# A change to a kernel

A Trainium2 kernel in Tile for eight cores. Each change is traced through the code before it is run; then its result is given, and at the end why.

## The inputs

From the reference program:

~~~python
D_MODEL = 1024
BATCH = 1
SEQ = 512
DEPTH = 1
CHUNK = 64
EPS = 1e-6
A_HEADS = 8
A_KV_HEADS = 2
A_HEAD_DIM = 64
A_GROUP = A_HEADS // A_KV_HEADS
A_WINDOW = 128
A_WINDOW_CHUNKS = A_WINDOW // CHUNK
REL_BUCKETS = 32
REL_MAX_DIST = 128
B_HEADS = 4
B_KEY_DIM = 128
B_VAL_DIM = 128
B_CONV = 4
B_CONV_CH = 2 * B_HEADS * B_KEY_DIM + B_HEADS * B_VAL_DIM
MEM_LEN = 256
X_HEADS = 4
X_HEAD_DIM = 128
N_GROUPS = 4
EXPERTS_PER_GROUP = 8
N_EXPERTS = N_GROUPS * EXPERTS_PER_GROUP
TOP_K_IN_GROUP = 2
D_EXPERT = 256
IN_SIZES = (A_HEADS * A_HEAD_DIM, A_KV_HEADS * A_HEAD_DIM, A_KV_HEADS * A_HEAD_DIM,
            B_HEADS * B_KEY_DIM, B_HEADS * B_KEY_DIM, B_HEADS * B_VAL_DIM, B_HEADS * B_VAL_DIM,
            B_HEADS, B_HEADS, D_MODEL, D_MODEL)
IN_COLS = sum(IN_SIZES)
kernel_name = "hybrid_swa_gdn_hmoe_block"
~~~

The reference program's inputs, by name, type and shape, before any split over the cores:

~~~text
x: bfloat16 [1, 512, 1024]
mem: bfloat16 [1, 256, 1024]
rel_bias_table: bfloat16 [32, 8]
norm_mix_g: bfloat16 [1, 1024]
w_in: bfloat16 [1, 1024, 4872]
a_sink: bfloat16 [1, 8]
b_conv_w: bfloat16 [1, 4, 1536]
b_A_log: bfloat16 [1, 4]
b_dt_bias: bfloat16 [1, 4]
b_norm_g: bfloat16 [1, 128]
w_up_a: bfloat16 [1, 512, 1024]
w_up_b: bfloat16 [1, 512, 1024]
w_out: bfloat16 [1, 1024, 1024]
norm_x_g: bfloat16 [1, 1024]
norm_mem_g: bfloat16 [1, 1024]
w_cq: bfloat16 [1, 1024, 512]
w_ck: bfloat16 [1, 1024, 512]
w_cv: bfloat16 [1, 1024, 512]
w_co: bfloat16 [1, 512, 1024]
norm_ffn_g: bfloat16 [1, 1024]
w_group_router: bfloat16 [1, 1024, 4]
b_group_router: bfloat16 [1, 4]
w_expert_router: bfloat16 [1, 1024, 32]
b_expert_router: bfloat16 [1, 32]
w_exp_gate: bfloat16 [1, 32, 1024, 256]
w_exp_up: bfloat16 [1, 32, 1024, 256]
w_exp_down: bfloat16 [1, 32, 256, 1024]
norm_final_g: bfloat16 [1024]
~~~

## The kernel

This version passes the check below. Parts that the changes do not touch are left out, as marked.

~~~python
import numpy as np
import ml_dtypes
import concourse.bass as bass
from concourse import mybir
BF = mybir.dt.bfloat16
F32 = mybir.dt.float32
AF = mybir.ActivationFunctionType
ALU = mybir.AluOpType
AX = mybir.AxisListType
ALLC = ("core_a", "core_b", "hbm")
GROUPS = [list(range(8))]
NEG = -30000.0
def input_shard_spec():
    return {
        "rel_bias_table": (None, ALLC),
        "a_sink": (None, ALLC),
        "b_A_log": (None, ("core_a", "core_b")),
        "b_dt_bias": (None, ("core_a", "core_b")),
        "w_ck": (None, None, ALLC),
        "w_cv": (None, None, ALLC),
        "w_exp_gate": (None, ALLC, None, None),
        "w_exp_up": (None, ALLC, None, None),
        "w_exp_down": (None, ALLC, None, None),
    }
_THR = [1, 2, 3, 4, 5, 6, 7, 8, 12, 16, 23, 32, 46, 64, 91]
def _bucket(rel):
    n = abs(rel)
    return (16 if rel > 0 else 0) + sum(n >= t for t in _THR)
def _consts():
    i = np.arange(128)
    r, c = i[:, None], i[None, :]
    same = (r // 64) == (c // 64)
    mats = {}
    mats["ident"] = np.eye(128)
    mats["ones"] = np.ones((128, 128))
    mats["U1"] = same & (r <= c)
    mats["SEL"] = same & (r > c)
    ch = np.zeros((128, 2))
    ch[:64, 0] = 1
    ch[64:, 1] = 1
    mats["CH"] = ch
    mats["MS"] = np.where(same & (r > c), 0.0, NEG)
    mats["MIT"] = np.where(same & (r <= c), 0.0, NEG)
    mats["D16"] = (r // 16) == (c // 16)
    mats["B32T"] = ((r // 32) == (c // 32)) & (r // 16 % 2 == 0) & (c // 16 % 2 == 1)
    mats["B64T"] = same & (r // 32 % 2 == 0) & (c // 32 % 2 == 1)
    mats["J"] = np.eye(128)[::-1]
    q = 127 - r
    j = np.arange(256)[None, :]
    kc = (j - 128) // 64
    qc = q // 64
    valid = (kc == qc) | (kc == qc - 1)
    mats["MR"] = np.where(valid, 0.0, NEG)
    oh = np.zeros((128, 384))
    for t in range(383):
        oh[_bucket(t - 255), t] = 1.0
    mats["OH"] = oh
    mats["FOLD"] = (r % 64) == (c % 64)
    mats["TRI"] = (r % 64) < (c % 64)
    mats["IOTA"] = np.tile(np.arange(1, 65)[None, :], (128, 1))
    offs, cols, o = {}, [], 0
    for k, m in mats.items():
        m = np.asarray(m, dtype=np.float32)
        offs[k] = (o, m.shape[1])
        cols.append(m)
        o += m.shape[1]
    return np.concatenate(cols, axis=1).astype(ml_dtypes.bfloat16), offs
def kernel(tc, ins, outs):
    import contextlib
    nc = tc.nc
    V, S, T, P, Y = nc.vector, nc.scalar, nc.tensor, nc.gpsimd, nc.sync
    out = outs[0]
    cnp, coff = _consts()
    cdram = nc.inline_tensor(cnp, name="k_consts")
    pid = nc.sync.partition_id()
    ppid = nc.gpsimd.partition_id()
    ds = bass.ds
    with contextlib.ExitStack() as st:
        pool = st.enter_context(tc.sbuf_pool(name="main", bufs=1))
        work = st.enter_context(tc.sbuf_pool(name="work", bufs=2))
        psum = st.enter_context(tc.psum_pool(name="ps", bufs=4))
        dram = st.enter_context(tc.tile_pool(name="dr", bufs=1, space=bass.MemoryType.DRAM))
        mst = st.enter_context(contextlib.ExitStack())
        cur = [mst.enter_context(tc.sbuf_pool(name="mix", bufs=1))]
        lvp = mst.enter_context(tc.sbuf_pool(name="lvp", bufs=12))
        tmp = mst.enter_context(tc.sbuf_pool(name="tmp", bufs=3))
        SH = {"x0": "s0", "AT": "s0", "x1": "s1", "GLI": "s1", "x2t": "s2", "R": "s2", "x3t": "s3", "kdz": "s3"}
        def tl(shape, dt=BF, name=None):
            return cur[0].tile(shape, dt, name=name, **({"tag": SH[name]} if name in SH else {}))
        def pl(shape, dt=BF, name=None, tag=None):
            return pool.tile(shape, dt, name=name, **({"tag": tag} if tag else {}))
        cnt = [0]
        def ps(shape=(128, 512), dt=F32, tag="a"):
            cnt[0] += 1
            return psum.tile(list(shape), dt, name=f"ps{cnt[0]}", tag=tag, bufs={"a": 4, "b": 2, "c": 2}[tag])
        def bc(ap, shape):
            return ap.to_broadcast(shape)
        x = ins["x"][0]
        xt = [tl([128, 1024], name=n) for n in ("x0", "x1", "x2t", "x3t")]
        cst = pl([128, cnp.shape[1]], name="cst")
        n1 = coff["MS"][0]
        rows = pl([64, 128], name="rows")
        V.memset(rows[:], 0.0)
        Y.dma_start(out=xt[0][:], in_=x[0:128, :])
        S.dma_start(out=cst[:, 0:n1], in_=cdram[:, 0:n1])
        for t in range(1, 4):
            Y.dma_start(out=xt[t][:], in_=x[t * 128:(t + 1) * 128, :])
        P.dma_start(out=rows[0:8, :], in_=ins["norm_mix_g"][0, :].rearrange("(a b) -> a b", b=128))
        phb = ppid // 2
        cw_ = ins["b_conv_w"][0]
        for j in range(3):
            P.dma_start(out=rows[40 + 4 * j:44 + 4 * j, :], in_=cw_[:, ds(phb * 128 + 512 * j, 128)])
        scl = tl([128, 4], name="scl")
        P.dma_start(out=scl[:, 1:2], in_=ins["b_A_log"][0, :].partition_broadcast(128))
        P.dma_start(out=scl[:, 2:3], in_=ins["b_dt_bias"][0, :].partition_broadcast(128))
        S.dma_start(out=cst[:, n1:], in_=cdram[:, n1:])
        def C(n, lo=0, hi=None):
            o, w = coff[n]
            hi = w if hi is None else hi
            return cst[:, o + lo:o + hi]
        ident = C("ident")
        hb = pid // 2
        win = ins["w_in"][0].rearrange("(k p) n -> p k n", p=128)
        wtm = tl([128, 8, 66], name="wtm")
        wk = tl([128, 8, 128], name="wk")
        wq = tl([128, 8, 128], name="wq")
        wv = tl([128, 8, 128], name="wv")
        wz = tl([128, 8, 128], name="wz")
        wsq = tl([128, 8, 64], name="wsq")
        wsk = tl([128, 8, 64], name="wsk")
        wg = tl([128, 8, 2, 128], name="wg")
        Y.dma_start(out=wtm[:, :, 64:65], in_=win[:, :, ds(hb + 2816, 1)])
        Y.dma_start(out=wtm[:, :, 65:66], in_=win[:, :, ds(hb + 2820, 1)])
        Y.dma_start(out=wtm[:, :, 0:64], in_=win[:, :, ds((pid // 4) * 64 + 640, 64)])
        Y.dma_start(out=wk[:], in_=win[:, :, ds(hb * 128 + 1280, 128)])
        Y.dma_start(out=wq[:], in_=win[:, :, ds(hb * 128 + 768, 128)])
        Y.dma_start(out=wv[:], in_=win[:, :, ds(hb * 128 + 1792, 128)])
        Y.dma_start(out=wsq[:], in_=win[:, :, ds(pid * 64, 64)])
        Y.dma_start(out=wsk[:], in_=win[:, :, ds((pid // 4) * 64 + 512, 64)])
        Y.dma_start(out=wz[:], in_=win[:, :, ds(hb * 128 + 2304, 128)])
# ... lines 141 to 143 left out
        P.dma_start(out=tabl[:], in_=ins["rel_bias_table"][:, :])
        P.dma_start(out=scl[:, 0:1], in_=ins["a_sink"][0, :].partition_broadcast(128))
        for i, n in ((1, "norm_x_g"), (2, "norm_mem_g"), (3, "norm_ffn_g")):
            P.dma_start(out=rows[i * 8:(i + 1) * 8, :], in_=ins[n][0, :].rearrange("(a b) -> a b", b=128))
        P.dma_start(out=rows[32:40, :], in_=ins["norm_final_g"][:].rearrange("(a b) -> a b", b=128))
        P.dma_start(out=rows[52:53, :], in_=ins["b_norm_g"][:, :])
# ... lines 150 to 179 left out
        for e in range(4):
            Y.dma_start(out=weg[:, e], in_=ins["w_exp_gate"][0, e].rearrange("(k p) n -> p k n", p=128))
        def const(val, name, p=128):
            t_ = pl([p, 1], F32, name=name)
            V.memset(t_[:], val)
            return t_
# ... lines 186 to 192 left out
        for i in range(14):
            T.matmul(pw[:], wz0[:, 0:128], wz0[:], start=True, stop=True)
        def gains(lo, hi, name):
            pt = ps([128, 64], BF, tag="b")
            T.transpose(pt[:], rows[:], ident[0:64, 0:64])
            c_ = pl([128, 64], F32, name=name)
            V.tensor_copy(c_[:, lo:hi], pt[:, lo:hi])
            return c_
# ... lines 201 to 204 left out
        def newton_rsqrt(dst, xv, n, scale, add, nm):
            v = work.tile([128, 8], F32, name="nv" + nm, tag="nv")
            V.tensor_scalar(v[:, 0:n], xv, scale, add, ALU.mult, ALU.add)
            y = work.tile([128, 8], F32, name="ny" + nm, tag="ny")
            t_ = work.tile([128, 8], F32, name="nt" + nm, tag="nt")
# ... lines 210 to 212 left out
            for it in range(3):
                V.tensor_tensor(t_[:, 0:n], y[:, 0:n], y[:, 0:n], ALU.mult)
                V.scalar_tensor_tensor(t_[:, 0:n], t_[:, 0:n], -0.5, v[:, 0:n], ALU.mult, ALU.mult)
                V.scalar_tensor_tensor(y[:, 0:n] if it < 2 else dst, t_[:, 0:n], 1.5, y[:, 0:n], ALU.add, ALU.mult)
            return v
        cg = gains(0, 8, "cg")
        def hnorm(src, t, dst, rs, g, tag):
            h = work.tile([128, 1024], BF, name="h", tag="h")
            V.tensor_scalar(h[:], src[:], rs, None, ALU.mult)
            pp = ps([128, 8, 128], BF, tag=tag)
            for k in range(8):
                T.transpose(pp[:, k, :], h[:, k * 128:(k + 1) * 128], ident)
            V.tensor_tensor(dst, pp[:], bc(g.unsqueeze(2), [128, 8, 128]), ALU.mult)
        def ssq(src, col, eng):
            junk = work.tile([128, 1024], BF, name="junk", tag="junk")
            if eng == "S":
                S.activation(junk[:], src[:], AF.Square, accum_out=ssx[:, col:col + 1])
            else:
                V.tensor_tensor_reduce(junk[:], src[:], src[:], 1.0, 0.0, ALU.mult, ALU.add, ssx[:, col:col + 1])
        for t in range(4):
            ssq(xt[t], t, "S" if t != 1 else "V")
            lnv = work.tile([128, 1], F32, name="lnv")
            S.activation(lnv[:], ssx[:, t:t + 1], AF.Ln, bias=eps[:], scale=1.0 / 1024)
# ... lines 236 to 241 left out
        for j in (1, 0, 2):
            P.tensor_tensor(dcv[:, j], bc(ident.unsqueeze(1), [128, 4, 128]),
                            bc(cols[:, 40 + 4 * j:44 + 4 * j].unsqueeze(2), [128, 4, 128]), ALU.mult)
        eA = tl([128, 1], F32, name="eA")
        S.activation(eA[:], scf[:, 1:2], AF.Exp)
        neA = tl([128, 1], F32, name="neA")
        V.tensor_scalar(neA[:], eA[:], -1.0, None, ALU.mult)
        def proj(w, tag, m=128):
            p_ = ps([m, 512], tag=tag)
            for k in range(8):
                T.matmul(p_[:], w(k), hT[:, k, :], start=(k == 0), stop=(k == 7))
            return p_
# ... lines 254 to 259 left out
        mab = tl([128, 4], F32, name="mab")
        V.tensor_single_scalar(mab[:], xa[:], 0.0, ALU.max)
        nab = tl([128, 4], F32, name="nab")
        V.scalar_tensor_tensor(nab[:], mab[:], -2.0, xa[:], ALU.mult, ALU.add)
# ... lines 264 to 266 left out
        NS = mybir.DependencyInfo(mybir.DependencyClass.NoSync, mybir.DependencyReason.DATA)
        def after(i, j):
            tc.add_manual_dep(i.ins, j.ins.name, NS, reason="act table order")
            return i
# ... lines 271 to 280 left out
        for nm, w, ci in (("k", wk, 1), ("q", wq, 0), ("v", wv, 2)):
# ... lines 282 to 284 left out
            if nm == "q":
                V.tensor_copy(raw[:, 4:516], p_[:])
            else:
                S.copy(raw[:, 4:516], p_[:])
            pc = ps(tag="a")
            for i in range(4):
                T.matmul(pc[:], dcv[:, ci, i, :], raw[:, 1 + i:513 + i], start=(i == 0), stop=(i == 3))
            th = tmp.tile([128, 512], BF, name=f"th{nm}", tag="t")
# ... lines 293 to 297 left out
        GU = tl([128, 4, 128], name="GU")
        GS = tl([128, 4, 128], name="GS")
# ... lines 300 to 312 left out
        pD = ps([128, 4, 128], tag="c")
        T.matmul(pD[:], C("U1"), GS[:], start=True, stop=False)
        T.matmul(pD[:], ident, bc(C("MS").unsqueeze(1), [128, 4, 128]), start=False, stop=True)
        dec = tl([128, 4, 128], name="dec")
        after(S.activation(dec[:], pD[:], AF.Exp), tblA)
        pDT = ps([128, 4, 128], tag="c")
        T.matmul(pDT[:], C("SEL"), GU[:], start=True, stop=False)
        T.matmul(pDT[:], ident, bc(C("MIT").unsqueeze(1), [128, 4, 128]), start=False, stop=True)
        decT = tl([128, 4, 128], name="decT")
        after(S.activation(decT[:], pDT[:], AF.Exp), tblA)
# ... lines 323 to 326 left out
        sqk = tmp.tile([128, 512], BF, name="sqk", tag="t")
# ... lines 328 to 350 left out
        for t in range(4):
            T.transpose(pLT[:, t, :], Lf[:, t, :], ident)
        def bm(n):
            return bc(C(n).unsqueeze(1), [128, 4, 128])
        N1 = tl([128, 4, 128], name="N1")
        V.tensor_tensor(N1[:], Lf[:], bm("D16"), ALU.mult)
        N1T = tl([128, 4, 128], name="N1T")
        V.tensor_tensor(N1T[:], pLT[:], bm("D16"), ALU.mult)
        def mm4(l, r):
            p_ = ps([128, 4, 128])
            for t in range(4):
                T.matmul(p_[:, t, :], l[:, t, :], r[:, t, :], start=True, stop=True)
            return p_
        def lv(nm):
            return lvp.tile([128, 4, 128], BF, name=nm, tag="lv")
        def evac(p_, nm, eng):
            d = lv(nm)
            if eng == "S":
                S.copy(d[:], p_[:])
            else:
                V.tensor_copy(d[:], p_[:])
            return d
        def evadd(p_, a, nm):
            d = lv(nm)
            V.tensor_tensor(d[:], p_[:], a[:], ALU.add)
            return d
# ... lines 377 to 379 left out
        N2T = evac(mm4(N1, N1T), "N2T", "V")
        P.tensor_tensor(X1[:], N1[:], bm("ident"), ALU.add)
        P.tensor_tensor(Y1[:], N1T[:], bm("ident"), ALU.add)
        LTs = tl([128, 4, 128], name="LTs")
        S.copy(LTs[:], pLT[:])
        N4 = evac(mm4(N2T, N2), "N4", "S")
        N4T = evac(mm4(N2, N2T), "N4T", "S")
# ... lines 387 to 411 left out
        GLI = tl([128, 8, 128], name="GLI")
        P.tensor_tensor(GLI[:], bc(ident.unsqueeze(1), [128, 8, 128]), bc(gcols[:, 8:16].unsqueeze(2), [128, 8, 128]), ALU.mult)
        R = tl([128, 4, 256], name="R")
        kdz = tl([128, 4, 2, 128], name="kdz")
        pk = ps([128, 4, 128], BF, tag="c")
        for t in range(4):
            T.transpose(pk[:, t, :], kT[:, t * 128:(t + 1) * 128], ident)
        pv = ps([128, 4, 128], BF, tag="c")
        for t in range(4):
            T.transpose(pv[:, t, :], vT[:, t * 128:(t + 1) * 128], ident)
        ktm = tl([128, 4, 128], name="ktm")
        S.copy(ktm[:], pk[:])
        vtm = tl([128, 4, 128], name="vtm")
        S.copy(vtm[:], pv[:])
        P.tensor_tensor(R[:, :, 0:128], vtm[:], bc(crv[:].unsqueeze(2), [128, 4, 128]), ALU.mult)
        P.tensor_tensor(R[:, :, 128:256], ktm[:], bc(crk[:].unsqueeze(2), [128, 4, 128]), ALU.mult)
        for j in range(2):
            P.tensor_tensor(kdz[:, :, j, :], ktm[:], bc(kds[:, :, j:j + 1], [128, 4, 128]), ALU.mult)
        qg = tl([128, 512], name="qg")
        P.tensor_tensor(qg[:], qT[:], gamB[:], ALU.mult)
# ... lines 432 to 441 left out
        p_ = proj(lambda k: wsq[:, k, :], "b", 64)
        aq = tl([64, 512], name="aq")
        S.activation(aq[:], p_[:], AF.Copy, scale=0.125)
        p_ = proj(lambda k: wsk[:, k, :], "b", 64)
# ... lines 446 to 451 left out
        bdr = dram.tile([1, 384], BF, name="bdr")
# ... lines 453 to 457 left out
        p_ = proj(lambda k: wz[:, k, :], "b")
        thz = tmp.tile([128, 512], BF, name="thz", tag="t")
        after(S.activation(thz[:], p_[:], AF.Tanh, scale=0.5), tblA)
        zz = tmp.tile([128, 512], BF, name="zz", tag="t")
# ... lines 462 to 468 left out
        for g in range(2):
            p_ = proj(lambda k: wg[:, k, g, :], "b")
            tg = tmp.tile([128, 512], BF, name="tg", tag="t")
# ... lines 472 to 483 left out
        PT_ = tl([128, 4, 2, 128], name="PT_")
        pya = ps([64, 512], tag="b")
        pes = tl([128, 4, 256], name="pes")
        for hf in range(2):
            p_ = ps([128, 2, 256], tag="c")
            for i in range(2):
                t = 2 * hf + i
                lo = 128 if t == 0 else 0
                T.matmul(p_[:, i, lo:], C("J"), rev[:, lo:], start=True, stop=False)
                T.matmul(p_[:, i, lo:], aq[:, t * 128:(t + 1) * 128], ak[:, t * 128 - 128 + lo:(t + 1) * 128], start=False, stop=True)
                V.reduce_max(mx[:, t:t + 1], p_[:, i, lo:], axis=AX.X)
            hs = slice(2 * hf, 2 * hf + 2)
            V.tensor_scalar(nmx[:, hs], mx[:, hs], scf[:, 0:1], -1.0, ALU.max, ALU.mult)
            for i in range(2):
                t = 2 * hf + i
                lo = 128 if t == 0 else 0
                after(S.activation(pes[:, t, lo:], p_[:, i, lo:], AF.Exp, bias=nmx[:, t:t + 1], accum_out=sm[:, t:t + 1]), tblA)
        V.tensor_scalar(es[:], nmx[:], scf[:, 0:1], None, ALU.add)
# ... lines 502 to 504 left out
        for t in range(4):
            lo = 128 if t == 0 else 0
            V.tensor_scalar(pes[:, t, lo:], pes[:, t, lo:], sm[:, t:t + 1], None, ALU.mult)
            i0 = 1 if t == 0 else 0
            ptp = ps([128, 2, 128], BF, tag="c")
            for i in range(i0, 2):
                T.transpose(ptp[:, i, :], pes[:, t, i * 128:(i + 1) * 128], ident)
            S.copy(PT_[:, t, i0:, :], ptp[:, i0:, :])
            for i in range(i0, 2):
                T.matmul(pya[:, t * 128:(t + 1) * 128], av[:, t - 1 + i, :], PT_[:, t, i, :], start=(i == i0), stop=(i == 1))
        senda = tl([64, 512], name="senda")
        S.copy(senda[:], pya[:])
        recva = pl([64, 8, 64], name="recva")
        with tc.collective(replica_groups=GROUPS, shared_outs=[recva[:]], sems=1) as cc:
# ... lines 519 to 531 left out
        AT = tl([128, 8, 128], name="AT")
        for hf in range(2):
            p_ = ps([128, 2, 256])
            for i in range(2):
                t = hf * 2 + i
                T.matmul(p_[:, i, :], wn[:, t, :], kdz[:, t].rearrange("p a b -> p (a b)"), start=True, stop=False)
                T.matmul(p_[:, i, :], ident, GLI[:, 2 * t:2 * t + 2, :].rearrange("p a b -> p (a b)"), start=False, stop=True)
            (S.copy if hf == 0 else V.tensor_copy)(AT[:, hf * 4:hf * 4 + 4, :].rearrange("p a b -> p (a b)"),
                                                   p_[:].rearrange("p a b -> p (a b)"))
        CT = tl([128, 4, 128], name="CT")
        p_ = ps([128, 4, 128])
        for t in range(4):
            T.matmul(p_[:, t, :], wn[:, t, :], aqkT[:, t, :], start=True, stop=False)
            T.matmul(p_[:, t, :], ident, qg[:, t * 128:(t + 1) * 128], start=False, stop=True)
        S.copy(CT[:], p_[:])
        Sn = [None]
        for n in range(7):
            p_ = ps([128, 128], tag="a")
            t, j = n // 2, n % 2
            T.matmul(p_[:], kdz[:, t, j, :], u0[:, t, :], start=True, stop=(n == 0))
            if n > 0:
                T.matmul(p_[:], AT[:, n, :], Sn[n][:], start=False, stop=True)
            s_ = tl([128, 128], name=f"S{n + 1}")
            V.tensor_copy(s_[:], p_[:])
# ... lines 556 to 561 left out
        for hf in range(2):
            cs_ = slice(hf * 256, hf * 256 + 256)
            po = ps([128, 256], tag="c")
            for tt in range(2):
                t = hf * 2 + tt
                T.matmul(po[:, tt * 128:(tt + 1) * 128], u0[:, t, :], aqkT[:, t, :], start=True, stop=False, skip_group_check=True)
                for j in range(2):
                    n = 2 * t + j
                    if n > 0:
                        T.matmul(po[:, (2 * tt + j) * 64:(2 * tt + j + 1) * 64], Sn[n][:], CT[:, t, j * 64:(j + 1) * 64], start=False, stop=True, skip_group_check=True)
            osq = tmp.tile([128, 256], BF, name="osq", tag="t")
            S.activation(osq[:], po[:], AF.Square)
            pn = ps([128, 256], tag="b")
            T.matmul(pn[:], C("ones"), sqq[:, cs_], start=True, stop=False)
            T.matmul(pn[:], C("ones"), osq[:], start=False, stop=True)
            lno = tmp.tile([128, 256], F32, name="lno", tag="t4")
            after(S.activation(lno[:], pn[:], AF.Ln, bias=epso[:], scale=1.0 / 128), tblB)
            ro = tmp.tile([128, 256], BF, name="ro", tag="t")
            after(S.activation(ro[:], lno[:], AF.Exp, scale=-0.5), tblB)
            oz = tmp.tile([128, 256], BF, name="oz", tag="t")
            V.tensor_tensor(oz[:], po[:], zg[:, cs_], ALU.mult)
            V.tensor_tensor(sendb[:, cs_], oz[:], ro[:], ALU.mult)
        with tc.collective(replica_groups=GROUPS, shared_outs=[recvb[:]], sems=1) as cc:
            inc = cc.remote_dma_broadcast_einops(recvb[:], sendb[:], remote_sem=cc.sems[0], rearrange="R p (S t) -> S p R t")
            cc.wait_inc(cc.sems[0], inc, acquire=[recvb[:]])
        mT = tl([128, 8, 256], name="mT")
        for t in range(2):
            ssq(memt[t], 4 + t, "V")
        newton_rsqrt(rsx[:, 4:6], ssx[:, 4:6], 2, 1.0 / 1024, 1e-6, "m")
        for t in range(2):
            hnorm(memt[t], t, mT[:, :, t * 128:(t + 1) * 128], rsx[:, 4 + t:5 + t], cols[:, 16:24], "b")
        kvs = tl([64, 256], name="kvs")
        p_ = ps([64, 256], tag="b")
        for k in range(8):
            T.matmul(p_[:], wck[:, k, :], mT[:, k, :], start=(k == 0), stop=(k == 7))
        V.tensor_copy(kvs[:], p_[:])
        p_ = ps([128, 2, 64], tag="b")
        for t in range(2):
            for k in range(8):
                T.matmul(p_[:, t, :], mT[:, k, t * 128:(t + 1) * 128], wcv[:, k, :], start=(k == 0), stop=(k == 7))
        vvs = tl([128, 2, 64], name="vvs")
        V.tensor_copy(vvs[:], p_[:])
        kg = dram.tile([8, 64, 256], BF, name="kg")
        vrec = pl([128, 2, 8, 64], name="vrec")
        with tc.collective(replica_groups=GROUPS, shared_outs=[kg[:], vrec[:]], sems=2) as cc:
            i1 = cc.remote_dma_broadcast_einops(kg[:], kvs[:], remote_sem=cc.sems[0], repeat="R p f -> S R p f")
            i2 = cc.remote_dma_broadcast_einops(vrec[:], vvs[:], remote_sem=cc.sems[1], repeat="R p i f -> S p i R f")
            cc.wait_inc(cc.sems[0], i1, acquire=[kg[:]])
            cc.wait_inc(cc.sems[1], i2, acquire=[vrec[:]])
        KT = pl([128, 4, 256], name="KT")
        P.dma_start(out=KT[:], in_=kg[:].rearrange("(h r) p f -> (r p) h f", r=2))
        xTo = pl([128, 8, 64], name="xTo")
        p_ = ps([128, 4, 128], BF, tag="b")
        for i in range(4):
            T.transpose(p_[:, i, :], xo[:, i * 128:(i + 1) * 128], ident)
        V.tensor_copy(xTo[:].rearrange("p (h i) t -> p i h t", h=2), p_[:].rearrange("p i (h t) -> p i h t", h=2))
        wrf = pl([128, 8, 36], F32, name="wrf")
        V.tensor_tensor(wrf[:], wr[:], bc(cols[:, 24:32].unsqueeze(2), [128, 8, 36]), ALU.mult)
        pA = ps([128, 8, 64], tag="b")
        for m in range(8):
            for r in range(8):
                T.matmul(pA[:, m, :], wupa[:, r, m * 128:(m + 1) * 128], recva[:, r, :], start=(r == 0), stop=(r == 7))
        ma = pl([128, 8, 64], name="ma")
        V.tensor_tensor(ma[:], pA[:], recvG[:, 0], ALU.mult)
        xoP = pl([128, 512], name="xoP")
        P.tensor_copy(xoP[:], xo[:])
        mst.close()
        cur[0] = st.enter_context(tc.sbuf_pool(name="late", bufs=1, reuse_waits="tile"))
        weu = tl([128, 4, 8, 256], name="weu")
        wed = tl([128, 4, 2, 1024], name="wed")
        for e in range(4):
            Y.dma_start(out=weu[:, e], in_=ins["w_exp_up"][0, e].rearrange("(k p) n -> p k n", p=128))
        for e in range(4):
            Y.dma_start(out=wed[:, e], in_=ins["w_exp_down"][0, e].rearrange("(k p) n -> p k n", p=128))
        mg = tl([128, 8, 64], name="mg")
        mb = tl([128, 8, 64], name="mb")
        for hf in range(2):
            ms = slice(hf * 4, hf * 4 + 4)
            pB = ps([128, 4, 64], tag="a")
            for m in range(4):
                for h in range(4):
                    T.matmul(pB[:, m, :], wupb[:, h, (hf * 4 + m) * 128:(hf * 4 + m + 1) * 128], recvb[:, 2 * h, :], start=(h == 0), stop=(h == 3))
            V.tensor_tensor(mb[:, ms], pB[:], recvG[:, 1, ms], ALU.mult)
            V.tensor_tensor(mg[:, ms], mb[:, ms], ma[:, ms], ALU.add)
        x1 = tl([128, 8, 64], F32, name="x1")
        p_ = ps([128, 8, 64], tag="a")
        for m in range(8):
            for k in range(8):
                T.matmul(p_[:, m, :], wout[:, k, m * 128:(m + 1) * 128], mg[:, k, :], start=(k == 0), stop=(k == 7))
        V.tensor_tensor(x1[:], p_[:], xTo[:], ALU.add)
        sq = tl([128, 8, 64], name="sq1")
        S.activation(sq[:], x1[:], AF.Square)
        xg = tl([128, 8, 64], name="xg1")
        V.tensor_tensor(xg[:], x1[:], bc(cols[:, 8:16].unsqueeze(2), [128, 8, 64]), ALU.mult)
        pn = ps([128, 64], tag="b")
        for k in range(8):
            T.matmul(pn[:], C("ones"), sq[:, k, :], start=(k == 0), stop=(k == 7))
        ln1 = tl([128, 64], F32, name="ln1")
        after(S.activation(ln1[:], pn[:], AF.Ln, bias=epsc[:], scale=128.0 / 1024), tblB)
        rs1 = tl([128, 64], F32, name="rs1")
        after(S.activation(rs1[:], ln1[:], AF.Exp, scale=-0.5), tblB)
        p_ = ps([128, 4, 64], tag="a")
        for m in range(4):
            for k in range(8):
                T.matmul(p_[:, m, :], wcq[:, k, m * 128:(m + 1) * 128], xg[:, k, :], start=(k == 0), stop=(k == 7))
        cq = tl([128, 4, 64], name="cq")
        V.tensor_tensor(cq[:], p_[:], bc(rs1[:].unsqueeze(1), [128, 4, 64]), ALU.mult)
        px = ps([128, 512], tag="c")
        T.matmul(px[:], ident, xoP[:], start=True, stop=False, skip_group_check=True)
        psc = ps([128, 2, 256], tag="a")
        for h in range(4):
            T.matmul(psc[(h // 2) * 64:(h // 2) * 64 + 64, h % 2, :], cq[:, h, :], KT[:, h, :], start=True, stop=True)
        for h in range(2):
            for k in range(8):
                T.matmul(px[h * 64:(h + 1) * 64, :], mg[:, k, :], wout[:, k, h * 512:(h + 1) * 512], start=False, stop=False, skip_group_check=True)
        cm = tl([128, 2], F32, name="cm")
        V.tensor_reduce(cm[:], psc[:], AX.X, ALU.max, negate=True)
        csm = tl([128, 2], F32, name="csm")
        ce = tl([128, 2, 256], name="ce")
        for h in range(2):
            after(S.activation(ce[:, h, :], psc[:, h, :], AF.Exp, bias=cm[:, h:h + 1], accum_out=csm[:, h:h + 1]), tblB)
        V.reciprocal(csm[:], csm[:])
        for h in range(2):
            V.tensor_scalar(ce[:, h, :], ce[:, h, :], csm[:, h:h + 1], None, ALU.mult)
        p_ = ps([128, 2, 2, 128], BF, tag="a")
        for h in range(2):
            for i in range(2):
                T.transpose(p_[:, h, i, :], ce[:, h, i * 128:(i + 1) * 128], ident)
        cT = tl([128, 2, 2, 128], name="cT")
        V.tensor_copy(cT[:], p_[:])
        p_ = ps([128, 4, 64], tag="a")
        for h in range(4):
            for i in range(2):
                T.matmul(p_[:, h, :], vrec[:, i, 2 * h:2 * h + 2, :].rearrange("p a b -> p (a b)"), cT[:, h % 2, i, (h // 2) * 64:(h // 2) * 64 + 64], start=(i == 0), stop=(i == 1))
        co = tl([128, 4, 64], name="co")
        V.tensor_copy(co[:], p_[:])
        p2 = ps([128, 8, 64], tag="a")
        for m in range(8):
            for k in range(4):
                T.matmul(p2[:, m, :], wco[:, k, m * 128:(m + 1) * 128], co[:, k, :], start=(k == 0), stop=(k == 3))
        for h in range(2):
            for k in range(4):
                T.matmul(px[h * 64:(h + 1) * 64, :], co[:, k, :], wco[:, k, h * 512:(h + 1) * 512], start=False, stop=(k == 3), skip_group_check=True)
        x2 = tl([128, 8, 64], F32, name="x2")
        V.tensor_tensor(x2[:], p2[:], x1[:], ALU.add)
        ss2 = tl([128, 1], F32, name="ss2")
        sqj = tl([128, 512], name="sqj")
# ... lines 709 to 716 left out
        after(S.activation(rs2[:], ln2[:], AF.Exp, scale=-0.5), tblB)
        h3 = tl([128, 512], name="h3")
        V.scalar_tensor_tensor(h3[:], px[:], rs2[:], gF[:], ALU.mult, ALU.mult)
        p_ = ps([64, 36], tag="a")
        for k in range(8):
# ... lines 722 to 724 left out
        ngm = tl([64, 1], F32, name="ngm")
        V.tensor_reduce(ngm[:], lg[:, 0:4], AX.X, ALU.max, negate=True)
        ge = tl([64, 4], F32, name="ge")
        gsum = tl([64, 1], F32, name="gsum")
        after(S.activation(ge[:], lg[:, 0:4], AF.Exp, bias=ngm[:], accum_out=gsum[:]), tblB)
        mk = tl([64, 4], F32, name="mk")
        V.tensor_scalar(mk[:], lg[:, 0:4], ngm[:], 0.0, ALU.add, ALU.is_lt)
        el = tl([64, 4, 8], F32, name="el")
        V.scalar_tensor_tensor(el[:], bc(mk[:].unsqueeze(2), [64, 4, 8]), -1e30, lg[:, 4:36].rearrange("p (a b) -> p a b", a=4), ALU.mult, ALU.add)
        elf = el[:].rearrange("p a b -> p (a b)")
        m8 = tl([64, 8], F32, name="m8")
        V.max(m8[:], elf)
        nm0 = tl([64, 1], F32, name="nm0")
        V.tensor_scalar(nm0[:], m8[:, 0:1], -1.0, None, ALU.mult)
        ex = tl([64, 32], F32, name="ex")
        after(S.activation(ex[:], elf, AF.Exp, bias=nm0[:]), tblB)
        e2 = tl([64, 1], F32, name="e2")
        lastB = after(S.activation(e2[:], m8[:, 1:2], AF.Exp, bias=nm0[:]), tblB)
        dn = tl([64, 1], F32, name="dn")
        V.scalar_tensor_tensor(dn[:], e2[:], 1.0, gsum[:], ALU.add, ALU.mult)
        V.reciprocal(dn[:], dn[:])
        sel = tl([64, 32], F32, name="sel")
        V.tensor_scalar(sel[:], elf, m8[:, 1:2], dn[:], ALU.is_ge, ALU.mult)
        cb = tl([64, 32], name="cb")
        V.tensor_tensor(cb[:], sel[:], ex[:], ALU.mult)
        tblC = after(S.preload_act_table_set("exp_and_others"), lastB)
        recv2 = tl([128, 8, 512], name="recv2")
        recvc = tl([128, 8, 4], name="recvc")
        with tc.collective(replica_groups=GROUPS, shared_outs=[recv2[:], recvc[:]], sems=2) as cc:
            i1 = cc.remote_dma_broadcast_einops(recv2[:], h3[:], remote_sem=cc.sems[0], repeat="R p f -> S p R f")
            i2 = 0
            for h in range(2):
                i2 += cc.remote_dma_broadcast_einops(recvc[h * 64:(h + 1) * 64], cb[:], remote_sem=cc.sems[1], rearrange="R p (S e) -> S p R e")
            cc.wait_inc(cc.sems[0], i1, acquire=[recv2[:]])
            cc.wait_inc(cc.sems[1], i2, acquire=[recvc[:]])
        mask = tl([128, 8, 4], name="mask")
        V.tensor_single_scalar(mask[:], recvc[:], 0.0, ALU.is_gt)
        pp = ps([128, 9, 4], tag="b")
        T.matmul(pp[:, 0:8, :], C("TRI")[0:64, :], mask[0:64], start=True, stop=False, skip_group_check=True)
        for r in range(8):
            T.matmul(pp[:, r + 1:, :], C("ones")[0:64, :], bc(mask[0:64, r:r + 1, :], [64, 8 - r, 4]), start=False, stop=(r == 7), skip_group_check=True)
        pos = tl([128, 8, 4], name="pos")
        V.scalar_tensor_tensor(pos[:], pp[:, 0:8, :], 1.0, mask[:], ALU.add, ALU.mult)
        posf = tl([128, 8, 4], F32, name="posf")
        most = tl([128, 1], I32, name="most")
        Pm = tl([128, 8, 4, 64], name="Pm")
        GT = tl([128, 8, 256], name="GT")
        cws = tl([128, 2], F32, name="cws")
        PTT = tl([128, 2, 512], name="PTT")
        Yb = tl([128, 2, 1024], name="Yb")
        hid = tl([128, 4, 2, 64], name="hid")
        the = [tl([128, 2, 128], name=f"the{j}") for j in range(2)]
        a1 = [tl([128, 2, 128], F32, name=f"a1{j}") for j in range(2)]
        part = tl([128, 8, 512], name="part")
        recv3 = tl([128, 8, 8, 64], name="recv3")
        tanhC = []
        def experts(first):
            for r in range(8):
                V.tensor_tensor(Pm[:, r], bc(C("IOTA").unsqueeze(1), [128, 4, 64]), bc(pos[:, r].unsqueeze(2), [128, 4, 64]), ALU.is_equal)
            if first:
                V.scalar_tensor_tensor(posf[:], pp[:, 0:8, :], 1.0, mask[:], ALU.add, ALU.mult)
                V.tensor_reduce(most[:], pp[:, 8, :], AX.X, ALU.max)
            pg = [ps([128, 2, 256], tag="a") for _ in range(4)]
            for r in range(8):
                for m in range(4):
                    for h in range(2):
                        hs = slice(h * 64, (h + 1) * 64)
                        T.matmul(pg[2 * h + m // 2][:, m % 2, :], recv2[hs, r, m * 128:(m + 1) * 128], Pm[hs, r].rearrange("p a b -> p (a b)"),
                                 start=(r == 0 and m % 2 == 0), stop=(r == 7), skip_group_check=True)
            for i in range(4):
                (S.copy if i % 2 == 0 else V.tensor_copy)(GT[:, 2 * i:2 * i + 2, :], pg[i][:])
            pcw = ps([128, 2, 4], tag="b")
            for j in range(2):
                for r in range(8):
                    T.matmul(pcw[:, j, :], Pm[0:64, r, 2 * j:2 * j + 2, :].rearrange("p a b -> p (a b)"), recvc[0:64, r, :], start=(r == 0), stop=(r == 7))
            pcf = pcw[:].rearrange("p a b -> p (a b)")
            V.tensor_scalar(cws[0:64, :], pcf[0:64, 0:7:6], 0.5, None, ALU.mult)
            V.tensor_scalar(cws[64:128, :], pcf[64:128, 1:8:6], 0.5, None, ALU.mult)
            ptt = ps([128, 2, 512], BF, tag="c")
            for j in range(2):
                for r in range(8):
                    T.transpose(ptt[:, j, r * 64:(r + 1) * 64], Pm[0:64, r, 2 * j:2 * j + 2, :].rearrange("p a b -> p (a b)"), ident[0:64, 0:64])
            S.copy(PTT[:], ptt[:])
            for j in range(2):
                pe_ = ps([128, 2, 4, 64], tag="b")
                for e2_ in range(2):
                    e = 2 * j + e2_
                    for m in range(4):
                        w = weg if m < 2 else weu
                        for k in range(8):
                            T.matmul(pe_[:, e2_, m, :], w[:, e, k, (m % 2) * 128:(m % 2 + 1) * 128], GT[:, k, e * 64:(e + 1) * 64], start=(k == 0), stop=(k == 7))
                gv = pe_[:, :, 0:2, :].rearrange("p e m s -> p e (m s)")
                uv = pe_[:, :, 2:4, :].rearrange("p e m s -> p e (m s)")
                th_i = S.activation(the[j][:], gv, AF.Tanh, scale=0.5)
                if first:
                    tanhC.append(after(th_i, tblC))
                V.scalar_tensor_tensor(a1[j][:], the[j][:], 1.0, gv, ALU.add, ALU.mult)
                V.tensor_tensor(hid[:, 2 * j:2 * j + 2].rearrange("p e m s -> p e (m s)"), a1[j][:], uv, ALU.mult)
                for c in range(2):
                    py = ps([128, 512], tag="a")
                    for e2_ in range(2):
                        e = 2 * j + e2_
                        for f in range(2):
                            T.matmul(py[e2_ * 64:(e2_ + 1) * 64, :], hid[:, e, f, :], wed[:, e, f, c * 512:(c + 1) * 512], start=(f == 0), stop=(f == 1), skip_group_check=True)
                    if c == 0:
                        S.activation(Yb[:, j, c * 512:(c + 1) * 512], py[:], AF.Copy, scale=cws[:, j:j + 1])
                    else:
                        V.tensor_scalar(Yb[:, j, c * 512:(c + 1) * 512], py[:], cws[:, j:j + 1], None, ALU.mult)
            for m in range(8):
                p_ = ps([128, 512], tag="a")
                for j in range(2):
                    T.matmul(p_[:], Yb[:, j, m * 128:(m + 1) * 128], PTT[:, j, :], start=(j == 0), stop=(j == 1))
                if not first:
                    V.tensor_tensor(part[:, m, :], p_[:], part[:, m, :], ALU.add)
                else:
                    (S.copy if m % 2 == 0 else V.tensor_copy)(part[:, m, :], p_[:])
        experts(True)
        nmost = nc.values_load(most[0:1, 0:1], min_val=0, max_val=512)
        with tc.If(nmost > 64):
            with tc.For_i(0, (nmost - 1) // 64):
                V.tensor_scalar(posf[:], posf[:], -64.0, None, ALU.add)
                V.tensor_copy(pos[:], posf[:])
                experts(False)
        tblD = S.preload_act_table_set("natural_log_exp_and_others")
        with tc.collective(replica_groups=GROUPS, shared_outs=[recv3[:]], sems=1) as cc:
            tot = 0
            for m in range(8):
                tot += cc.remote_dma_broadcast_einops(recv3[:, :, m, :], part[:, m, :], remote_sem=cc.sems[0], rearrange="R p (S t) -> S p R t")
            cc.wait_inc(cc.sems[0], tot, acquire=[recv3[:]])
        p_ = ps([128, 8, 64], tag="c")
        for r in range(8):
            T.matmul(p_[:], ident, recv3[:, r], start=(r == 0), stop=(r == 7))
        x3 = tl([128, 8, 64], F32, name="x3")
        V.tensor_tensor(x3[:], p_[:], x2[:], ALU.add)
        sq3 = tl([128, 8, 64], name="sq3")
        S.activation(sq3[:], x3[:], AF.Square)
        xg3 = tl([128, 8, 64], F32, name="xg3")
        V.tensor_tensor(xg3[:], x3[:], bc(cols[:, 32:40].unsqueeze(2), [128, 8, 64]), ALU.mult)
        pn = ps([128, 64], tag="b")
        for k in range(8):
            T.matmul(pn[:], C("ones"), sq3[:, k, :], start=(k == 0), stop=(k == 7))
        ln3 = tl([128, 64], F32, name="ln3")
        after(S.activation(ln3[:], pn[:], AF.Ln, bias=eps[:], scale=1.0 / 1024), tblD)
        rs3 = tl([128, 64], F32, name="rs3")
        after(S.activation(rs3[:], ln3[:], AF.Exp, scale=-0.5), tblD)
        yT = tl([128, 8, 64], name="yT")
        V.tensor_tensor(yT[:], xg3[:], bc(rs3[:].unsqueeze(1), [128, 8, 64]), ALU.mult)
        pt = ps([128, 512], BF, tag="c")
        for k in range(8):
            h = k // 4
            T.transpose(pt[h * 64:(h + 1) * 64, (k % 4) * 128:(k % 4 + 1) * 128], yT[:, k, :], ident)
        yo = tl([128, 512], name="yo")
        V.tensor_copy(yo[:], pt[:])
        recv4 = tl([128, 8, 512], name="recv4")
        with tc.collective(replica_groups=GROUPS, shared_outs=[recv4[:]], sems=1) as cc:
            inc = cc.remote_dma_broadcast_einops(recv4[:], yo[:], remote_sem=cc.sems[0], repeat="R p f -> S p R f")
            cc.wait_inc(cc.sems[0], inc, acquire=[recv4[:]])
        for h in range(2):
            (Y if h == 0 else S).dma_start(out=out[0].rearrange("(r p) (h f) -> h p r f", p=64, h=2)[h], in_=recv4[h * 64:(h + 1) * 64])
~~~

## The check

Each version is built for the chip and then run in the instruction-level simulator with its race detector on. The run must end, and the outputs must be finite and agree with the reference within bounds. A version can fail by a data race, a semaphore race, a deadlock, NaN or inf, wrong values, a read of memory that it has not written, or a refusal by the build. The simulator fills memory that was never written with NaN and refuses most reads of bytes that still belong to an earlier tile. Tile gives a tile its slot at its first write; tiles of one tag take their slots in the order in which the code first writes them, while other ready work may be reordered; a deadlock over slots is found when the kernel is built.

## Change 1, to the kernel above

~~~diff
--- before.py
+++ after.py
@@ -84,7 +84,8 @@
         cur = [mst.enter_context(tc.sbuf_pool(name="mix", bufs=1))]
         lvp = mst.enter_context(tc.sbuf_pool(name="lvp", bufs=12))
         tmp = mst.enter_context(tc.sbuf_pool(name="tmp", bufs=3))
-        SH = {"x0": "s0", "AT": "s0", "x1": "s1", "GLI": "s1", "x2t": "s2", "R": "s2", "x3t": "s3", "kdz": "s3"}
+        SH = {"x0": "s0", "AT": "s0", "x1": "s1", "GLI": "s1", "x2t": "s2", "R": "s2", "x3t": "s3", "kdz": "s3",
+              "xa1": "v0", "x3": "v0", "sq1": "v1", "sq3": "v1", "xg1": "v2", "yT": "v2", "h3": "v3", "yo": "v3"}
         def tl(shape, dt=BF, name=None):
             return cur[0].tile(shape, dt, name=name, **({"tag": SH[name]} if name in SH else {}))
         def pl(shape, dt=BF, name=None, tag=None):
@@ -627,6 +628,8 @@
         P.tensor_copy(xoP[:], xo[:])
         mst.close()
         cur[0] = st.enter_context(tc.sbuf_pool(name="late", bufs=1, reuse_waits="tile"))
+        xtra = tl([128, 8, 512], name="xtra")
+        P.memset(xtra[:], 0.0)
         weu = tl([128, 4, 8, 256], name="weu")
         wed = tl([128, 4, 2, 1024], name="wed")
         for e in range(4):
@@ -643,7 +646,7 @@
                     T.matmul(pB[:, m, :], wupb[:, h, (hf * 4 + m) * 128:(hf * 4 + m + 1) * 128], recvb[:, 2 * h, :], start=(h == 0), stop=(h == 3))
             V.tensor_tensor(mb[:, ms], pB[:], recvG[:, 1, ms], ALU.mult)
             V.tensor_tensor(mg[:, ms], mb[:, ms], ma[:, ms], ALU.add)
-        x1 = tl([128, 8, 64], F32, name="x1")
+        x1 = tl([128, 8, 64], F32, name="xa1")
         p_ = ps([128, 8, 64], tag="a")
         for m in range(8):
             for k in range(8):
@@ -778,12 +781,12 @@
         part = tl([128, 8, 512], name="part")
         recv3 = tl([128, 8, 8, 64], name="recv3")
         tanhC = []
-        def experts(first):
+        pos2 = tl([128, 8, 4], name="pos2")
+        Pm2 = part[:, :, 0:256].rearrange("p r (e s) -> p r e s", e=4)
+        def slots(Pm, pos):
             for r in range(8):
                 V.tensor_tensor(Pm[:, r], bc(C("IOTA").unsqueeze(1), [128, 4, 64]), bc(pos[:, r].unsqueeze(2), [128, 4, 64]), ALU.is_equal)
-            if first:
-                V.scalar_tensor_tensor(posf[:], pp[:, 0:8, :], 1.0, mask[:], ALU.add, ALU.mult)
-                V.tensor_reduce(most[:], pp[:, 8, :], AX.X, ALU.max)
+        def experts(first, Pm):
             pg = [ps([128, 2, 256], tag="a") for _ in range(4)]
             for r in range(8):
                 for m in range(4):
@@ -832,19 +835,25 @@
                         V.tensor_scalar(Yb[:, j, c * 512:(c + 1) * 512], py[:], cws[:, j:j + 1], None, ALU.mult)
             for m in range(8):
                 p_ = ps([128, 512], tag="a")
+                onS = first and m % 3 == 2
                 for j in range(2):
-                    T.matmul(p_[:], Yb[:, j, m * 128:(m + 1) * 128], PTT[:, j, :], start=(j == 0), stop=(j == 1))
-                if not first:
-                    V.tensor_tensor(part[:, m, :], p_[:], part[:, m, :], ALU.add)
+                    T.matmul(p_[:], Yb[:, j, m * 128:(m + 1) * 128], PTT[:, j, :], start=(j == 0), stop=(j == 1 and not onS))
+                if onS:
+                    T.matmul(p_[:], ident, xtra[:, m, :], start=False, stop=True)
+                    S.copy(part[:, m, :], p_[:])
                 else:
-                    (S.copy if m % 2 == 0 else V.tensor_copy)(part[:, m, :], p_[:])
-        experts(True)
+                    V.tensor_tensor((part if first else xtra)[:, m, :], p_[:], xtra[:, m, :], ALU.add)
+        V.tensor_reduce(most[:], pp[:, 8, :], AX.X, ALU.max)
+        slots(Pm, pos)
+        V.scalar_tensor_tensor(posf[:], pp[:, 0:8, :], 1.0, mask[:], ALU.add, ALU.mult)
         nmost = nc.values_load(most[0:1, 0:1], min_val=0, max_val=512)
         with tc.If(nmost > 64):
             with tc.For_i(0, (nmost - 1) // 64):
                 V.tensor_scalar(posf[:], posf[:], -64.0, None, ALU.add)
-                V.tensor_copy(pos[:], posf[:])
-                experts(False)
+                V.tensor_copy(pos2[:], posf[:])
+                slots(Pm2, pos2)
+                experts(False, Pm2)
+        experts(True, Pm)
         tblD = S.preload_act_table_set("natural_log_exp_and_others")
         with tc.collective(replica_groups=GROUPS, shared_outs=[recv3[:]], sems=1) as cc:
             tot = 0
~~~

### Trace

1. The hunks in order.
 - `SH` gains four pairs: `xa1`/`x3` on v0, `sq1`/`sq3` on v1, `xg1`/`yT` on v2, `h3`/`yo` on v3.
 - The late pool gains `xtra`, bf16 [128, 8, 512], with a `P.memset`.
 - The late `x1` is renamed `xa1`, so it leaves tag s1.
 - `pos2` and the view `Pm2` of `part[:, :, 0:256]` are new. `slots` is split out of `experts`, which takes `Pm` as a parameter.
 - The last loop of `experts` now adds `xtra`, through PE for m = 2, 5 or through V otherwise. The overflow loop writes `xtra`.
 - `experts(True, Pm)` moves behind the `If`. `most` and `posf` are computed before it.

2. Pair v0. Both tiles are F32 [128, 8, 64], 2048 bytes. Does anything read `x1` after `x3` is written? Its readers are `sq`, `xg` and `V.tensor_tensor(x2[:], p2[:], x1[:], ALU.add)`. `x3` is written by `V.tensor_tensor(x3[:], p_[:], x2[:], ALU.add)`, which needs `x2` itself. The order is a data chain, so one slot cannot close a cycle.

3. Pairs v1 and v2, each bf16, 1024 bytes. `sq1` is read by the ones-matmuls into `pn`, whose result leads through `rs1` to `cq` and everything later. `xg1` is read by the `wcq` matmuls that feed `cq`. `sq3` and `yT` derive from `x3`. The earlier tile's readers precede the later tile's first write.

4. Pair v3. `h3` is the source of the `recv2` broadcast; `yo` is written from `pt` at the end. Could `yo` overwrite `h3` while it is being sent? Tile's release of `h3` depends on all accessors, the send included, and the send needs nothing that `yo` produces. The printed code releases other send sources in the same way: `kvs` and `vvs` go back at `mst.close()` and their bytes are reused. The left-out lines 709 to 716 come before `h3`, and 722 to 724 may read it, still far ahead of `yo`.

5. Space. `xtra` adds 8·512·2 = 8192 bytes and `pos2` 64 bytes. Sharing saves 2048 + 1024 + 1024 + 1024 = 5120. Net growth is 3136 bytes before padding. The main pool is partly left out, so a total cannot be formed.

6. `xtra` initial value. Who writes it before the first read? `P.memset(xtra[:], 0.0)` covers all 8·512 elements, in SBUF, which GpSimd may write. As a late tile it waits for the mix tiles that held its bytes. Their accessors are all coded before `mst.close()`, and none needs a later P instruction, so P is not locked. Memset on V or S is not needed.

7. `Pm2`. `part[:, :, 0:256]` has row step 512; splitting 256 as (4, 64) gives [128, 8, 4, 64] with steps 512, 64, 1. `Pm2[:, r]` is [128, 4, 64], which is what `slots` writes. For r = 0 it covers elements 0 to 255, for r = 4 it covers 2048 to 2303, for r = 7 it covers 3584 to 3839 of 4096: in bounds. `Pm[hs, r].rearrange("p a b -> p (a b)")` merges, since 64·1 equals the step of `e`. The slice `2 * j:2 * j + 2` merges to 128 likewise.

8. Does an overflow pass destroy live `part` data? In `experts(False, Pm2)` the destination is `(part if first else xtra)`, hence `xtra`; `part` holds only the one-hot. Trip 1 writes `Pm2` on V, T reads it for `pg`, `pcw`, `ptt`; trip 2 rewrites it after the loop's back edge. Afterwards `experts(True, Pm)` writes all of `part[:, m, :]`, m = 0..7, so the one-hot never reaches the send. The write after read on `part` goes through tracked accesses of one tile.

9. Values. Before the `If`, `slots(Pm, pos)` builds slots 1 to 64 and `posf` is the fp32 position. With nmost = 130 there are (130 − 1)//64 = 2 trips: 65..128 becomes 1..64, then 129..130 becomes 1..2. An unselected entry goes 0, −64, −128 and matches no IOTA value. `pos2` is separate, so `pos` and `Pm` survive for the main pass. With nmost = 64 there are none, and `xtra` stays 0.

10. Final sum. For m = 0, 1, 3, 4, 6, 7 V adds one PSUM operand and one SBUF operand, legal by the Trainium skill's PSUM page, which limits VectorE to one PSUM tensor input. For m = 2 and m = 5 `onS` holds: matmul j = 0 has start True, j = 1 has stop `True and not True` = False, then `T.matmul(p_[:], ident, xtra[:, m, :], start=False, stop=True)` adds identity times `xtra`. Operands are bf16, output 512 fp32, one bank. For `first=False` `onS` is False, and j = 1 closes the group. Each m gets `xtra` exactly once.

11. PSUM slots. `pp` has tag b with 2 bufs. Its last reads are `most` and `posf`, both now before `values_load`, so it is free when the loop asks for `pcw` and `pe_`. All other psum tiles of a trip are released inside the trip. `experts` allocates the same numbers per tag as before.

12. Activation tables. `tblD` has no `after` and no `If` now stands between it and the Tanh of `experts(True)`. Could it be hoisted ahead of them? Possibly; but the Trainium skill's ScalarE page says a back-end pass puts a load before every activation that needs one, so that would cost time rather than values. `after(th_i, tblC)` now crosses the `If`; it points backward in the program and closes no cycle.

13. First writes inside the conditional. `GT`, `cws`, `PTT`, `Yb`, `hid`, `the`, `a1` and `part` are now first written inside `If`/`For_i`, and rewritten outside. If the branch is skipped, does the main pass read anything unwritten? `GT` is filled by four copies of two blocks, `cws` by both halves, `PTT` whole, `Yb` for j, c in {0, 1}, `hid` for both j: each before its reader in `experts(True)`. `pos2` is read only within the loop. What remains is whether slot waits of the late pool placed at such a first write also hold on the skipped path. The control-flow block is scheduled as a discrete unit and `nmost` depends on `most`, `recvc` and so on the whole attention phase; no printed line shows the waits lost.

14. Per-core control. `nmost` may differ by core, but the loop contains no collective, so no core waits on another inside it.

15. Weighing. The shared tags follow data chains, the arithmetic is complete on both paths, and operands are legal. The riskiest new access is `Pm2` in `part`, closed by the full rewrite of `part[:, m, :]` after the `If`. Residual doubt lies with the tiles that get their slot inside the conditional and with the unsummed space. The forecast is a pass.

Verdict before the run: it passes the check (chance of passing: 70 in 100).

### Result

The version passed the check.

## Why change 1 passed

A near version deadlocked:

~~~text
concourse.bass_interp.DeadlockException: Deadlock detected!
Tile ps94_1595 (needed by I-1481, BassTileLoopBlock from kernel.py::849) is waiting for a slot of tag 'b' of pool 'ps' (bufs=2); only 1 of that tag's slots is held (by ps89_1430), but this control-flow block can't start until as many are free as its body uses.
If the tiles on a line above must be live at the same time, raise bufs= for their tag or give some of them another tag.
Core 0, ins I-1824, InstTensorScalarPtr from kernel.py::854 deadlocked waiting for instruction I-1520, InstTensorTensor from kernel.py::786 to complete in instruction I-1824
[cut]
~~~

From that version to this one:

~~~diff
--- before.py
+++ after.py
@@ -782,8 +782,10 @@
         recv3 = tl([128, 8, 8, 64], name="recv3")
         tanhC = []
-        def slots():
+        pos2 = tl([128, 8, 4], name="pos2")
+        Pm2 = part[:, :, 0:256].rearrange("p r (e s) -> p r e s", e=4)
+        def slots(Pm, pos):
             for r in range(8):
                 V.tensor_tensor(Pm[:, r], bc(C("IOTA").unsqueeze(1), [128, 4, 64]), bc(pos[:, r].unsqueeze(2), [128, 4, 64]), ALU.is_equal)
-        def experts(first):
+        def experts(first, Pm):
             pg = [ps([128, 2, 256], tag="a") for _ in range(4)]
             for r in range(8):
@@ -843,16 +845,14 @@
                     V.tensor_tensor((part if first else xtra)[:, m, :], p_[:], xtra[:, m, :], ALU.add)
         V.tensor_reduce(most[:], pp[:, 8, :], AX.X, ALU.max)
-        slots()
+        slots(Pm, pos)
+        V.scalar_tensor_tensor(posf[:], pp[:, 0:8, :], 1.0, mask[:], ALU.add, ALU.mult)
         nmost = nc.values_load(most[0:1, 0:1], min_val=0, max_val=512)
         with tc.If(nmost > 64):
-            V.scalar_tensor_tensor(posf[:], pp[:, 0:8, :], 1.0, mask[:], ALU.add, ALU.mult)
             with tc.For_i(0, (nmost - 1) // 64):
                 V.tensor_scalar(posf[:], posf[:], -64.0, None, ALU.add)
-                V.tensor_copy(pos[:], posf[:])
-                slots()
-                experts(False)
-            V.scalar_tensor_tensor(pos[:], pp[:, 0:8, :], 1.0, mask[:], ALU.add, ALU.mult)
-            slots()
-        experts(True)
+                V.tensor_copy(pos2[:], posf[:])
+                slots(Pm2, pos2)
+                experts(False, Pm2)
+        experts(True, Pm)
         tblD = S.preload_act_table_set("natural_log_exp_and_others")
         with tc.collective(replica_groups=GROUPS, shared_outs=[recv3[:]], sems=1) as cc:
~~~

The near version broke on tag `b` of pool `ps`, which has 2 slots. There `pp` held one, and the loop body uses both, for `pcw` and the two `pe_` tiles. The rule comes from the message: a "control-flow block can't start until as many are free as its body uses".

In this version the last reads of `pp` are `V.tensor_reduce(most[:], pp[:, 8, :], ...)` and the `posf` `scalar_tensor_tensor`. Both stand before `nc.values_load`, so `pp` is released before the `If`.

The near version read `pp` inside the `If`, and again after the loop to restore `pos`. Counting lines from its hunk headers, 849 is `For_i`, 854 is that restore and 786 is the `is_equal` in `slots`. The loop waits for a slot held by ps89_1430. `ps()` numbers its tiles in call order: the four `pg` tiles stand between `pp` and the body's first tag `b` tile, `pcw`, so with `pcw` as ps94, `pp` is ps89. That slot goes back only after the restore (I-1824), which in turn waits for I-1520, a write of the one-hot that reads the `pos` being restored. Of the three `slots()` calls only the one inside the loop can close the circle: the first precedes the loop and the last follows the restore.

The restore was needed because the loop overwrote `pos` and `Pm`. `pos2` and `Pm2` leave both intact, so no read of `pp` remains after the loop. In the kernel before the change, `pp` was likewise last read ahead of the `If`, inside `experts(True)`.

The trace in hindsight. The forecast was right. Step 11 decided it: the last reads of `pp`, `most` and `posf`, come before `values_load`, so its tag `b` slot is free for the loop. Step 15 named `Pm2` in `part` as the riskiest access, while the near run broke on `pp`. Recounted: 8192 + 64 − 5120 = 3136 bytes, 2 trips for nmost = 130, and m = 2 and 5 on PE. The pass settles for the build and simulator the doubts about the unsummed space (step 5) and the slots taken first inside the conditional (step 13). Steps 4 and 5 rested partly on left-out lines, and step 13 ended on an open guess. The effect on a chip was not run.

To carry over. When work moves into or ahead of a Tile control-flow block, count per PSUM tag the slots its body needs and list each tile of that tag that is written before the block and read inside or after it. With 2 slots and a body that needs both, such a tile stops the block from starting if the body does not use it and its last read has to wait for the block.
